# A change to a kernel

A Trainium2 kernel in Tile. Each change is traced through the code before it is run; then its result is given, and at the end why.

## The inputs

From the reference program:

~~~python
D_MODEL = 1024
BATCH = 1
SEQ = 1024
DEPTH = 1
DEC_BATCH = 8
DEC_SEQ = 16
PAST_LEN = 512
CHUNK = 64
Q_BLOCK = 128
A_HEADS = 4
A_QK_DIM = 64
A_V_DIM = 128
A_WIDTH = A_HEADS * A_V_DIM
R_HEADS = 4
R_K_DIM = 128
R_V_DIM = 128
R_WIDTH = R_HEADS * R_V_DIM
D_FF = 2816
CONV_W = 3
N_BUCKETS = 32
MAX_DISTANCE = 128
ROPE_BASE = 10000.0
EPS = 1e-6
NEG_INF = -1e30
kernel_name = 'hymba_diffattn_retnet_convffn_adaln_step'
_first_inputs = setup_inputs
_narrow_inputs = setup_inputs
~~~

The reference program's inputs, by name, type and shape:

~~~text
x_prompt: float32 [1, 1024, 1024]
x_sample: float32 [8, 16, 1024]
cache_k: float32 [1, 8, 512, 4, 128]
cache_v: float32 [1, 8, 512, 4, 128]
state_ret: float32 [1, 8, 4, 128, 128]
state_conv: float32 [1, 8, 2, 5632]
c_prompt: float32 [1, 1024]
c_sample: float32 [8, 1024]
w_ada: float32 [1, 1024, 6144]
b_ada: float32 [1, 6144]
g_mix: float32 [1, 1024]
w_in: float32 [1, 1024, 3584]
lambda_q1: float32 [1, 64]
lambda_k1: float32 [1, 64]
lambda_q2: float32 [1, 64]
lambda_k2: float32 [1, 64]
g_sub_a: float32 [1, 128]
g_sub_r: float32 [1, 128]
w_out: float32 [1, 1024, 1024]
g_ffn: float32 [1, 1024]
w_up: float32 [1, 1024, 5632]
w_conv: float32 [1, 3, 5632]
b_conv: float32 [1, 5632]
w_down: float32 [1, 2816, 1024]
rel_bias: float32 [32, 4]
g_final: float32 [1024]
~~~

## The kernel

This version passes the check below. Parts that the changes do not touch are left out, as marked.

~~~python
from contextlib import ExitStack
import concourse.bass as bass
import concourse.tile as tile
from concourse import mybir
from concourse._compat import with_exitstack
F32 = mybir.dt.float32
F32R = mybir.dt.float32r
BF16 = mybir.dt.bfloat16
ACTF = mybir.ActivationFunctionType
ALU = mybir.AluOpType
AX = mybir.AxisListType
PSUM = bass.MemoryType.PSUM
D = 1024
SEQ = 1024
NB = 8
TD = 16
PAST = 512
NT = 9
NTOK = 1152
NH = 4
DFF = 2816
NFT = DFF // 128
# ... lines 23 to 26 left out
UW = 2 + SEQ + NB * (TD + 2)
YW = UW - 2
C_ID, C_J, C_J16, C_SELD, C_SEL, C_HALF, C_SUM = 0, 128, 256, 384, 512, 768, 770
C_W = 802
# ... lines 31 to 41 stand in the diff
        return tc.tile_pool(name=name, bufs=bufs, **kw)
    def split(hi, lo, src):
        S.copy(hi, src)
        V.tensor_tensor(out=lo, in0=src, in1=hi.bitcast(F32), op=ALU.subtract)
    def mm3(out, sh, sl, mh, ml, first, last):
# ... lines 47 to 54 stand in the diff
    d_x1 = tc.dram_tile([NTOK, D], F32, name="d_x1")
    d_on = tc.dram_tile([NTOK, 512], F32, name="d_on")
    d_b = tc.dram_tile([NH, 384], F32, name="d_b")
    cst = ctx.enter_context(pool("cst"))
    ident_all = cst.tile([128, C_W], F32, name="ident_all")
    nc.sync.dma_start(ident_all, i["cpack"])
    ident = ident_all[:, C_ID:C_ID + 128]
    anti = ident_all[:, C_J:C_J + 128]
    anti16 = ident_all[:, C_J16:C_J16 + 128]
# ... lines 64 to 86 left out
    aux = wst.enter_context(pool("stg", side="right"))
    wp = wst.enter_context(pool("w", side="right"))
    def w4(shape, dt, name):
        return wp.tile(shape, dt, tag="w4", bufs=6, name=name)
    psd = ctx.enter_context(pool("psd", space=PSUM))
    def dn():
        return psd.tile([128, 512], F32, tag="dn", bufs=2, name="dn")
    def tp():
        return psd.tile([128, 4, 128], F32, tag="tp", bufs=2, name="tp")
# ... lines 96 to 100 left out
        V.tensor_scalar(out=r, in0=ss, scalar1=1.0 / dim, scalar2=EPS, op0=ALU.mult, op1=ALU.add)
        G.tensor_tensor(out=r, in0=r, in1=nhalf[:, 0:n], op=ALU.pow)
        return r
    def load_w(base, c, tiles=None):
        a, b = tiles or ([w4([128, 4, 256], F32R, "w") for _ in range(2)] for _ in range(2))
        if len(a) == 1:
            a, b = ([x_[0][:, 0:4], x_[0][:, 4:8]] for x_ in (a, b))
        for q in range(4):
            raw = wp.tile([128, 2, 256], F32, tag="raw", bufs=3, name="raw")
            nc.sync.dma_start(raw, w_in[q * 256:(q + 1) * 256, base + c:base + c + 256]
                              .rearrange("(k p) f -> p k f", p=128))
            sl = slice(q % 2 * 2, q % 2 * 2 + 2)
            split(a[q // 2][:, sl], b[q // 2][:, sl], raw)
        return [(a[k // 4][:, k % 4], b[k // 4][:, k % 4]) for k in range(8)]
    def load_wt(base, c):
        a, b = (w4([128, 8, 128], F32R, "w") for _ in range(2))
        for q in range(2):
            raw = wp.tile([128, 4, 128], F32, tag="raw", bufs=3, name="raw")
            nc.sync.dma_start(raw, w_in[q * 512:(q + 1) * 512, base + c:base + c + 128]
                              .rearrange("(k p) f -> p k f", p=128))
            split(a[:, 4 * q:4 * q + 4], b[:, 4 * q:4 * q + 4], raw)
        return a, b
    def with_extra(pl):
        def f():
            t_ = [pl.tile([128, 4, 256], F32R, tag="wx", bufs=2, name="w") for _ in range(2)]
# ... lines 126 to 141 stand in the diff
        if can() and units[0][2] is None:
            units[0][2] = units[0][0]()
    def later(ns, fn):
        pend.append((prog["now"] + ns, fn))
    def step():
        while pend and pend[0][0] <= prog["now"]:
# ... lines 148 to 169 left out
    def drain(done):
        while prog["done"] < done and (units or prog["cur"]):
            step()
        prog["bal"] = 0.0
    def drain_all():
        while units or prog["cur"]:
# ... lines 176 to 187 stand in the diff
            V.tensor_tensor(out=sg.rearrange("p (a d) -> p a d", d=64), in0=ps_.rearrange("p (a d) -> p a d", d=64),
                            in1=cs[:, 0].unsqueeze(1).to_broadcast([128, 4, 64]), op=ALU.mult)
            V.scalar_tensor_tensor(out=tm[:, :, 0], in0=pv[:, :, 1], scalar=-1.0, in1=sb, op0=ALU.mult, op1=ALU.mult)
            V.tensor_tensor(out=tm[:, :, 1], in0=pv[:, :, 0], in1=sb, op=ALU.mult)
            G.tensor_tensor(out=sg, in0=sg, in1=tm.rearrange("p h a d -> p (h a d)"), op=ALU.add)
        elif pfx == "gr":
            S.activation(out=sg, in_=ps_, func=ACTF.Silu)
        elif t % 2:
            S.copy(sg, ps_)
        else:
            V.tensor_copy(sg, ps_)
        nc.scalar.dma_start(d, sg)
    def dst_of(pfx, c):
        if pfx == "v":
            a, b = i["v_prompt"], i["v_sample"]
# ... lines 203 to 210 stand in the diff
        r = rstd_of(pl, ss, n, 128)
        V.tensor_tensor(out=src, in0=src, in1=r.unsqueeze(2).to_broadcast([128, n, 128]), op=ALU.mult)
# ... lines 213 to 219 stand in the diff
        nc.sync.dma_start(c_sb[1:9], i["c_sample"])
        S.activation(out=c_sb, in_=c_sb, func=ACTF.Silu)
        cT = sp.tile([128, 8, 32], F32, name="cT")
        pt = tp().rearrange("p a b -> p (a b)")[:, 0:256].rearrange("p (k r) -> p k r", k=8)
        for k in range(8):
            T.transpose(pt[:, k], c_sb[:, k * 128:(k + 1) * 128], ident[0:32, 0:32])
# ... lines 226 to 239 left out
        for src, n, dst in ((rows1, 106, cv1), (rows2, 88, cv2), (rows3, 48, cv3)):
# ... lines 241 to 246 left out
        for t in order:
            xt = sp.tile([128, D], F32, tag="x", bufs=3, name="xt")
            nc.sync.dma_start(xt, xrow(t))
            ss = sp.tile([128, 1], F32, tag="ss", bufs=3, name="ss")
            jk = sp.tile([128, D], BF16, tag="jk", bufs=1, name="jk")
# ... lines 252 to 262 left out
        def ada_third(th):
# ... lines 264 to 269 left out
            for k in range(8):
                w_ = []
                for q in range(2):
                    w_.append(sp.tile([128, 1024], F32, tag="wa", bufs=4, name="wa"))
                    c0 = th * 2048 + q * 1024
# ... lines 275 to 288 left out
        w0 = load_w(VA, 0)
        acc = [dn(), dn()] + [ps.tile([128, 512], F32, name=f"acc{a_}") for a_ in range(3)]
        def ada_k(kt):
            wa = []
            for s_ in range(2):
                if kt % 2:
                    w_ = w4([128, 8, 128], F32, "wa")
                else:
                    w_ = sp.tile([128, 8, 128], F32, tag="wa", bufs=4, name="wa")
                c0 = s_ * D + kt * 128
# ... lines 299 to 324 left out
        def acc_k(kt):
            for t in range(NT):
                ps_ = acc[t // 2][:, t % 2 * 256:t % 2 * 256 + 256]
                first = kt == 0 and t % 2 == 0
                T.matmul(ps_, lhsT=hs(hhi, kt, t), rhs=w0[kt][0], start=first, stop=False, skip_group_check=True)
                T.matmul(ps_, lhsT=hs(hhi, kt, t), rhs=w0[kt][1], start=False, stop=False, skip_group_check=True)
                T.matmul(ps_, lhsT=hs(hlo, kt, t), rhs=w0[kt][0], start=False, stop=(kt == 7), skip_group_check=True)
        for kt in range(8):
            ada_k(kt)
            if kt:
                acc_k(kt - 1)
# ... lines 336 to 342 stand in the diff
            nc.sync.dma_start(lv[:, n_], bass.AP(src.tensor, src.offset, [[0, 128], [1, 64]]))
        lp = sp.tile([128, 2, 64], F32, name="lp")
        V.tensor_tensor(out=lp, in0=lv[:, 0::2], in1=lv[:, 1::2], op=ALU.mult)
        ls = sp.tile([128, 2], F32, name="ls")
        V.tensor_reduce(out=ls, in_=lp, op=ALU.add, axis=AX.X)
        S.activation(out=ls, in_=ls, func=ACTF.Exp)
        V.tensor_tensor(out=nlam, in0=ls[:, 1:2], in1=ls[:, 0:1], op=ALU.subtract)
# ... lines 350 to 356 stand in the diff
        pb = ps.tile([128, 512], F32, tag="pa", bufs=1, name="pb")
        T.matmul(pb[0:NH, 0:384], lhsT=rb, rhs=oh, start=True, stop=True)
        bv = sp.tile([NH, 384], F32, name="bv")
        V.tensor_copy(bv, pb[0:NH, 0:384])
        nc.sync.dma_start(d_b, bv)
        pv = ada_third(1)
        put(mB[1], pv, 2)
# ... lines 364 to 370 stand in the diff
        add_dense("vr", VR, 256, wx)
        add_dense("kr", KR, 0)
        drain_all()
    prog["done"] = 0
    man = ExitStack()
    man.enter_context(tc.manual_schedule(engines={mybir.EngineType.PE}))
    with ExitStack() as st:
# ... lines 378 to 382 left out
        def build_nb():
            for h in range(NH):
                hk = ap.tile([128, 256], F32, tag="t2", bufs=2, name="hk")
# ... lines 386 to 402 left out
        def dense_t(nm, h, w_):
# ... lines 404 to 408 left out
            L, H = slice(0, 64), slice(64, 128)
            for blk in range(3):
                n = 384 if blk < 2 else 256
                sl = slice(blk * 384, blk * 384 + n)
                pb = dn()
                for k in range(8):
                    mm3(pb[:, 0:384], a[:, k], b[:, k], hhi[:, k, blk * 384:blk * 384 + 384],
                        hlo[:, k, blk * 384:blk * 384 + 384], k == 0, k == 7)
                    yield 480
                if nm == "q":
                    qs = tl["qs"]
                    for x_, z_, hf in ((L, H, 0), (H, L, 1)):
                        S.activation(out=qs[x_, hf, sl], in_=pb[x_, 0:n], func=ACTF.Copy, scale=0.125)
# ... lines 422 to 430 stand in the diff
                khi, klo = tl["khi"], tl["klo"]
                for x_, z_, hf in ((L, H, 0), (H, L, 1)):
                    S.copy(khi[x_, hf, sl], pb[x_, 0:n])
                    V.tensor_tensor(out=klo[x_, hf, sl], in0=pb[x_, 0:n], in1=khi[x_, hf, sl].bitcast(F32),
                                    op=ALU.subtract)
                    G.tensor_copy(khi[z_, hf, sl], khi[x_, hf, sl])
# ... lines 437 to 482 left out
        def weighted(h, vt, qb, e, sm, pTs):
            if qb % 4 == 0:
                o4s[0] = ap.tile([128, 4, 128], F32, tag="o4", bufs=2, name="o4")
            o4 = o4s[0]
# ... lines 487 to 493 left out
        def heads_out(h, qb, o4):
            p_ = tp()
            for n in range(4):
                T.transpose(p_[:, n], o4[:, n], ident)
            om = ap.tile([128, 512], F32, tag="t2", bufs=2, name="om")
# ... lines 499 to 505 stand in the diff
        def spare():
            return [[ap.tile([128, 8, 256], F32R, tag=z_, bufs=2, name="w")] for z_ in ("khi", "klo")]
# ... lines 508 to 510 left out
        drain(2)
        vt = load_v(0)
# ... lines 513 to 519 stand in the diff
                if qb2 == 0:
# ... lines 521 to 553 stand in the diff
            kcs[b] = dp.tile([128, 4, 512], F32, tag="kc", bufs=2, name="kc")
            nc.sync.dma_start(kcs[b], i["cache_k"][b].rearrange("(n p) f -> p n f", p=128))
        def load_vc(b):
            vc = dp.tile([128, 4, 512], F32, tag="vc", bufs=2, name="vc")
            vn = dp.tile([TD, 512], F32, tag="vn", bufs=1, name="vn")
# ... lines 559 to 575 left out
        def dscore(b, KT):
            s_ = pva.tile([128, 1024], F32, tag="sc", bufs=2, name="sc")
            for (c0, c1) in ((0, 512), (512, 528)):
                for h in range(NH):
                    T.matmul(s_[32 * h:32 * h + 32, c0:c1], lhsT=qbd[:, h, b].rearrange("p a t -> p (a t)"),
                             rhs=KT[:, h, c0:c1], start=True, stop=True, skip_group_check=True)
            sm = dp.tile([128, 4], F32, tag="sm", bufs=3, name="sm")
            nk = PAST + TD
            V.tensor_tensor(out=s_[:, 384:nk], in0=s_[:, 384:nk], in1=nbs, op=ALU.add)
            V.tensor_reduce(out=sm[:, 0:1], in_=s_[:, 0:nk], op=ALU.max, axis=AX.X, negate=True)
# ... lines 586 to 592 stand in the diff
            pT = dp.tile([128, 5, 128], F32, tag="pT", bufs=2, name="pT")
            p_ = tp()
            for n in range(4):
                T.matmul(p_[:, n], lhsT=e[:, n * 128:n * 128 + 128], rhs=dm, start=True, stop=True)
            S.copy(pT[:, 0:4], p_)
# ... lines 598 to 601 left out
        def dout(b, pT):
            if b % 4 == 0:
                o4s[0] = dp.tile([128, 4, 128], F32, tag="o4", bufs=1, name="o4")
            o4 = o4s[0]
            vc, vn = vcs.pop(b)
            po = tp().rearrange("p a b -> p (a b)")
            for n in range(5):
                for h in range(NH):
                    lt = pT[:, n, 32 * h:32 * h + 32] if n < 4 else pT[0:TD, 4, 32 * h:32 * h + 32]
                    rt = vc[:, n, h * 128:h * 128 + 128] if n < 4 else vn[:, h * 128:h * 128 + 128]
                    T.matmul(po[32 * h:32 * h + 32, 0:128], lhsT=lt, rhs=rt, start=(n == 0), stop=(n == 4),
# ... lines 613 to 619 stand in the diff
            for n in range(4):
                T.transpose(p_[:, n], o4[:, n], ident)
            for n in range(4):
                S.activation(out=om[:, :, b - 3 + n],
# ... lines 624 to 636 stand in the diff
            if b < NB:
                if b + 1 < NB:
# ... lines 639 to 650 left out
        while pend:
            fill(500)
        drain(10)
        nc.sync.dma_start(d_m[0:4, :, SEQ:NTOK].rearrange("h p c -> p h c"), om.rearrange("p h b t -> p h (b t)"))
# ... lines 655 to 676 stand in the diff
        G.tensor_tensor(out=on, in0=on, in1=sg, op=ALU.mult)
        return raw, on
    def pro2(raw, on):
        p_ = tp()
        for h in range(NH):
            T.transpose(p_[:, h], on[:, h * 128:(h + 1) * 128], ident)
        S.activation(out=raw[:, 4:8], in_=p_, func=ACTF.Copy, scale=g_sr)
        mh = c1.tile([128, 8, 128], F32R, tag="mh", bufs=2, name="mh")
        ml = c1.tile([128, 8, 128], F32R, tag="ml", bufs=2, name="ml")
# ... lines 686 to 692 stand in the diff
            return pr_.tile([128, 4, 128], F32, tag="r", bufs=4, name="rt")
        rc = rp.tile([128, R_P], F32, name="rc")
        nc.sync.dma_start(rc, i["rpack"][:, 0:R_P])
        stt = rp.tile([128, NH, 128], F32, name="state")
# ... lines 697 to 703 stand in the diff
        lds = {}
        def load_t(t):
            rows = slice(t * 128, (t + 1) * 128)
            ld = {}
            for n_ in ("qr", "kr", "vr"):
                ld[n_] = rp.tile([128, NH, 128], F32, tag="ld" + n_, bufs=2, name="ld")
                nc.sync.dma_start(ld[n_].rearrange("p h d -> p (h d)"), d_r[n_][rows])
            lds[t] = ld["qr"], ld["kr"], ld["vr"]
        def rflip(t):
            q, k, v = lds[t]
            pq = rt()
            for h in range(NH):
                T.transpose(pq[:, h], q[:, h], ident)
            QT = rp.tile([128, NH, 128], F32, tag="QT", bufs=2, name="QT")
            S.copy(QT, pq)
# ... lines 719 to 725 stand in the diff
                T.transpose(pk[:, h], k[:, h], ident)
            KT = rp.tile([128, NH, 128], F32, tag="KT", bufs=2, name="KT")
            S.copy(KT, pk)
            kd = []
            for off in ((R_KP,) if t < 8 else (R_KE, R_KO)):
                x_ = rp.tile([128, NH, 128], F32, tag="QT" if kd else "Kd", bufs=2, name="Kd")
                G.tensor_tensor(out=x_, in0=k, in1=rc[:, off:off + 4].unsqueeze(2).to_broadcast([128, NH, 128]),
                                op=ALU.mult)
                kd.append(x_)
            return QT, KT, qd, kd
        def rscore(t, QT, KT):
            pS = rt()
# ... lines 738 to 744 stand in the diff
            q, k, v = lds.pop(t)
            po = rt().rearrange("p a b -> p (a b)")
            if t < 8:
                for h in range(NH):
                    T.matmul(po[:, h * 128:h * 128 + 128], lhsT=AT[:, h], rhs=v[:, h], start=True, stop=(t == 0))
# ... lines 750 to 785 left out
            os_ = rp.tile([128, NH, 128], F32, tag="os", bufs=2, name="os")
            ss = rp.tile([128, NH], F32, tag="ss", bufs=2, name="ss")
# ... lines 788 to 790 left out
            r = rstd_of(rp, ss, NH, 128)
            V.tensor_tensor(out=os_, in0=pv, in1=r.unsqueeze(2).to_broadcast([128, NH, 128]), op=ALU.mult)
            nc.sync.dma_start(d_on[rows], os_.rearrange("p h e -> p (h e)"))
        sbs = {}
        def load_s(b):
# ... lines 796 to 806 stand in the diff
        for n in range(NT + 1):
            t = seq[n] if n < NT else None
            if n < NT:
                QT, KT, qd, kd = rflip(t)
            fill(RF)
            if last:
                rout(*last)
# ... lines 814 to 823 stand in the diff
            if n < NT:
                last = (t, rscore(t, QT, KT), qd, kd)
            if n == 8:
                ms[0] = pro2(*px)
                px = pro(1)
# ... lines 829 to 863 stand in the diff
            S.activation(out=xn, in_=xt, func=ACTF.Square, accum_out=ss)
            r = rstd_of(c2, ss, 1, D)
            V.tensor_scalar_mul(xn, xt, r)
            hf_ = c2.tile([128, 8, 128], F32, tag="hfc", bufs=1, name="hfc")
            A, B = mA[1], mB[1]
            for q in range(2):
                p_ = ct()
                for k in range(4):
                    T.transpose(p_[:, k], xn[:, (4 * q + k) * 128:(4 * q + k + 1) * 128], ident)
                for k in range(4):
                    kk = 4 * q + k
                    if t < 8:
                        V.tensor_scalar(out=hf_[:, kk], in0=p_[:, k], scalar1=A[:, kk, 0:1], scalar2=B[:, kk, 0:1],
                                        op0=ALU.mult, op1=ALU.add)
                    else:
                        hv = hf_[:, kk].rearrange("p (b t) -> p b t", t=TD)
                        V.tensor_tensor(out=hv, in0=p_[:, k].rearrange("p (b t) -> p b t", t=TD),
                                        in1=A[:, kk, 1:9].unsqueeze(2).to_broadcast([128, NB, TD]), op=ALU.mult)
# ... lines 882 to 936 stand in the diff
            for s in range(2):
                U = fp.tile([128, UW], F32, tag="U", bufs=2, name="U")
                G.memset(U[:, 0:2], 0.0)
                us = U[:, U0:].rearrange("p (b c) -> p b c", c=TD + 2)
                G.tensor_copy(us[:, :, 0:2], scT.rearrange("p (b j) k -> p b j k", j=2)[:, :, :, kts[s]])
# ... lines 942 to 948 stand in the diff
                if blk < 2:
                    S.copy(U[:, 2 + blk * 384:2 + blk * 384 + 384], pb[:, 0:384])
                else:
                    S.copy(U[:, 770:1026], pb[:, 0:256])
                    S.copy(U[:, U0:].rearrange("p (b c) -> p b c", c=TD + 2)[:, :, 2:],
# ... lines 954 to 976 left out
            def new_y():
                ys.append(fp.tile([128, UW], F32, tag="y", bufs=3, name="y"))
# ... lines 979 to 1003 left out
        def load_wd(ft):
            w_ = [w4([128, D], F32R, n_) for n_ in ("wgh", "wgl", "wdh", "wdl")]
            for hf in range(2):
                sl = slice(hf * 512, hf * 512 + 512)
                raw = wp.tile([128, 512], F32, tag="raw", bufs=3, name="raw")
# ... lines 1009 to 1018 left out
        def down(ft):
            gs, ws = [gated.pop(ft)], [load_wd(ft)]
            for t in range(NT):
                for hf in range(2):
                    sl = slice(hf * 512, hf * 512 + 512)
                    p_ = tp().rearrange("p a b -> p (a b)") if hf else dn()
                    down_mm(p_, t, sl, gs, ws)
                    if ft == 0 and t == 8:
                        S.copy(facc[:, t, sl], p_)
# ... lines 1028 to 1042 stand in the diff
        ws = [load_wd(NFT - 2), load_wd(NFT - 1)]
        gtp = gate_f(1)
        x1s = fp.tile([128, D], F32, tag="U", bufs=2, name="x1")
        nc.sync.dma_start(x1s, d_x1[SEQ:NTOK])
        for t in (8, 0, 1, 2, 3, 4, 5, 6, 7):
            f = facc[:, t]
# ... lines 1049 to 1055 stand in the diff
                V.tensor_tensor(out=f[:, sl], in0=f[:, sl], in1=p_, op=ALU.add)
                if t == 8:
                    V.tensor_tensor(out=f[:, sl], in0=f[:, sl], in1=gtp[:, sl], op=ALU.mult)
                    V.tensor_tensor(out=f[:, sl], in0=f[:, sl], in1=x1s[:, sl], op=ALU.add)
            ss = fp.tile([128, 1], F32, tag="ss", bufs=2, name="ss")
            tm = fp.tile([128, D], F32, tag="y", bufs=3, name="tm")
# ... lines 1062 to 1066 left out
        for n in range(7):
# ... lines 1068 to 1070 left out
            sr = fp.tile([128, 128], F32, tag="sr", bufs=1, name="sr")
# ... lines 1072 to 1081 left out
_SHAPES = {"x_prompt": (1024, 1024), "x_sample": (128, 1024), "cache_k": (8, 512, 512), "cache_v": (8, 512, 512),
# ... lines 1083 to 1087 left out
def _consts():
    import math
    import numpy as np
    f = np.float32
    n = np.arange(128)
# ... lines 1093 to 1099 stand in the diff
        if r == 0:
            cp[p, C_SEL:C_SEL + 128] = 1
        elif r <= NB:
            cp[p, C_SEL + 128 + (r - 1) * TD:C_SEL + 128 + r * TD] = 1
    cp[:, C_HALF] = (n // 16) % 2 == 0
    cp[:, C_HALF + 1] = (n // 16) % 2 == 1
    cp[n, C_SUM + n % 32] = 1
    rp = np.zeros((128, R_W), np.float64)
# ... lines 1108 to 1111 left out
    for h in range(NH):
        g = 1.0 - 2.0 ** (-5.0 - h)
        dec = np.where(ii >= jj, g ** np.maximum(ii - jj, 0), 0.0) * sc
# ... lines 1115 to 1128 left out
    rope = np.stack([co, si], 1).astype(f)
# ... lines 1130 to 1133 left out
    oh = (np.arange(32)[:, None] == bucket[None]).astype(f)
    oh[15] -= 1
    return {"cpack": cp, "rpack": rp.astype(f), "rope": rope, "onehot": oh}
def kernel(**inputs):
# ... lines 1138 to 1143 left out
    src = {n: _np.ascontiguousarray(inputs[n]).reshape(s) for n, s in _SHAPES.items()}
# ... lines 1145 to 1150 left out
    for n, _, s in _OUTS:
# ... lines 1152 to 1156 left out
~~~

## The check

Each version is built for the chip and then run in the instruction-level simulator with its race detector on. The run must end, and the outputs must be finite and agree with the reference within bounds. A version can fail by a data race, a semaphore race, a deadlock, NaN or inf, wrong values, a read of memory that it has not written, or a refusal by the build. The simulator fills memory that was never written with NaN and refuses most reads of bytes that still belong to an earlier tile. Tile gives a tile its slot at its first write; tiles of one tag take their slots in the order in which the code first writes them, while other ready work may be reordered; a deadlock over slots is found when the kernel is built.

## Change 1, to the kernel above

~~~diff
--- before.py
+++ after.py
@@ -31,11 +31,9 @@
 R_DP, R_QP, R_KP, R_KE, R_KO, R_DS, R_QE, R_QO = 0, 512, 1024, 1028, 1032, 1036, 1548, 2060
 R_P, R_W = 1036, 2572
 QA, KA, VA, QR, KR, VR, GR = 0, 512, 1024, 1536, 2048, 2560, 3072
-MARKS = []
 @with_exitstack
 def body(ctx: ExitStack, tc: tile.TileContext, i):
     nc = tc.nc
-    mk = lambda l: MARKS.append((int(nc.get_next_instruction_name().split('-')[1]), l))
     V, S, G, T = nc.vector, nc.scalar, nc.gpsimd, nc.tensor
     gam = [1.0 - 2.0 ** (-5.0 - h) for h in range(NH)]
     def pool(name, bufs=1, **kw):
@@ -47,8 +45,7 @@
         T.matmul(out, lhsT=sh, rhs=mh, start=first, stop=False)
         T.matmul(out, lhsT=sh, rhs=ml, start=False, stop=False)
         T.matmul(out, lhsT=sl, rhs=mh, start=False, stop=last)
-    mk('cst')
-    d_qs = tc.dram_tile([NH, 128, 128], F32, name="d_qs")
+    d_qs = tc.dram_tile([128, NH, NB * 2 * TD], F32, name="d_qs")
     d_ks = tc.dram_tile([NH, 128, 128], F32, name="d_ks")
     d_r = {n: tc.dram_tile([NTOK, 512], F32, name="d_" + n) for n in ("qr", "kr", "vr", "gr")}
     d_m = tc.dram_tile([4, 128, NTOK], F32, name="d_m")
@@ -126,16 +123,16 @@
             u_ = [w4([128, 4, 256], F32R, "w") for _ in range(2)]
             return [t_[0], u_[0]], [t_[1], u_[1]]
         return f
-    def dense(pfx, base, c, w_):
+    def dense(pfx, base, c, w_, rope):
         for t in range(NT):
             ps_ = dn()
             for k in range(8):
                 mm3(ps_[:, 0:256], hs(hhi, k, t), hs(hlo, k, t), w_[k][0], w_[k][1], k == 0, k == 7)
                 yield 320
-            evac(pfx, c, t, ps_[:, 0:256])
-    units, pend, prog = [], [], {"cur": None, "bal": 0.0, "now": 0.0, "done": 0, "lim": 99}
+            evac(pfx, c, t, ps_[:, 0:256], rope)
+    units, pend, prog = [], [], {"cur": None, "bal": 0.0, "now": 0.0, "done": 0, "lim": 99, "rope": None}
     def add_dense(pfx, base, c, tiles=None):
-        units.append([lambda: load_w(base, c, tiles and tiles()), lambda w_: dense(pfx, base, c, w_), None])
+        units.append([lambda: load_w(base, c, tiles and tiles()), lambda w_: dense(pfx, base, c, w_, prog["rope"]), None])
     def can():
         return units and prog["done"] + (prog["cur"] is not None) < prog["lim"]
     def prefetch():
@@ -176,12 +173,15 @@
             step()
         while pend:
             pend.pop(0)[1]()
-    def evac(pfx, c, t, ps_):
+    def evac(pfx, c, t, ps_, rope=None):
         d = dst_of(pfx, c)(t)
         sg = aux.tile([128, 256], F32, tag="sg", bufs=3, name="sg")
         if pfx in ("qr", "kr"):
-            cs = aux.tile([128, 2, 64], F32, tag="cs", bufs=2, name="cs")
-            nc.sync.dma_start(cs, i["rope"][t * 128:(t + 1) * 128])
+            if rope is not None:
+                cs = rope[:, t]
+            else:
+                cs = aux.tile([128, 2, 64], F32, tag="cs", bufs=2, name="cs")
+                nc.sync.dma_start(cs, i["rope"][t * 128:(t + 1) * 128])
             tm = aux.tile([128, 2, 2, 64], F32, tag="rot", bufs=2, name="rot")
             pv = ps_.rearrange("p (h a d) -> p h a d", h=2, a=2)
             sb = cs[:, 1].unsqueeze(1).to_broadcast([128, 2, 64])
@@ -203,8 +203,8 @@
             return lambda t: (a[t * 128:(t + 1) * 128, c:c + 256] if t < 8 else b[:, c:c + 256])
         d = d_r[pfx]
         return lambda t: d[t * 128:(t + 1) * 128, c:c + 256]
-    def small_norm(pl, src, n):
-        sq = pl.tile([128, n, 128], F32, tag="t2", bufs=2, name="sq")
+    def small_norm(pl, src, n, bufs=2):
+        sq = pl.tile([128, n, 128], F32, tag="t2", bufs=bufs, name="sq")
         V.tensor_tensor(out=sq, in0=src, in1=src, op=ALU.mult)
         ss = pl.tile([128, n], F32, tag="ssn", bufs=2, name="ssn")
         V.tensor_reduce(out=ss, in_=sq, op=ALU.add, axis=AX.X)
@@ -213,7 +213,6 @@
     with ExitStack() as st:
         ps = st.enter_context(pool("ps0", space=PSUM))
         sp = st.enter_context(pool("start"))
-        mk('start')
         c_sb = sp.tile([32, D], F32, tag="x", bufs=3, name="c_sb")
         V.memset(c_sb, 0.0)
         nc.sync.dma_start(c_sb[0:1], i["c_prompt"])
@@ -336,7 +335,6 @@
         acc_k(7)
         for t in range(NT):
             evac("v", 0, t, acc[t // 2][:, t % 2 * 256:t % 2 * 256 + 256])
-        mk('ada12')
         lv = sp.tile([128, 4, 64], F32, name="lv")
         for n_, nm in enumerate(("lambda_q1", "lambda_k1", "lambda_q2", "lambda_k2")):
             src = i[nm]
@@ -350,7 +348,7 @@
         V.tensor_scalar_add(nlam, nlam, -LAM0)
         V.scalar_tensor_tensor(out=lamcol, in0=ident_all[:, C_HALF + 1:C_HALF + 2], scalar=nlam,
                                in1=ident_all[:, C_HALF:C_HALF + 1], op0=ALU.mult, op1=ALU.add)
-        oh = sp.tile([32, 384], F32, name="oh")
+        oh = sp.tile([128, 512], F32, tag="jk", bufs=1, name="oh")[0:32, 0:384]
         rb = sp.tile([32, NH], F32, name="rb")
         nc.sync.dma_start(oh, i["onehot"])
         nc.sync.dma_start(rb, i["rel_bias"])
@@ -364,7 +362,6 @@
         pv = ada_third(2)
         put(mA[1], pv, 0)
         scale1(mA[1], g_ffn)
-        mk('A0')
         wx = with_extra(sp)
         add_dense("v", VA, 256, wx)
         add_dense("vr", VR, 0)
@@ -422,9 +419,12 @@
                         V.scalar_tensor_tensor(out=qs[z_, hf, sl], in0=pb[x_, 0:n], scalar=0.125,
                                                in1=qs[x_, hf, sl].bitcast(F32), op0=ALU.mult, op1=ALU.subtract)
                     if blk == 2:
-                        st_ = aux.tile([128, 128], F32, tag="ss", bufs=1, name="st_")
-                        S.activation(out=st_, in_=pb[:, 256:384], func=ACTF.Copy, scale=0.125)
-                        nc.scalar.dma_start(d_qs[h], st_)
+                        st_ = aux.tile([128, NB, 2, TD], F32, tag="ss", bufs=1, name="st_")
+                        G.memset(st_, 0.0)
+                        for x_, hf in ((L, 0), (H, 1)):
+                            S.activation(out=st_[x_, :, hf], in_=pb[x_, 256:384].rearrange("p (b t) -> p b t", t=TD),
+                                         func=ACTF.Copy, scale=0.125)
+                        nc.scalar.dma_start(d_qs[:, h], st_.rearrange("p b a t -> p (b a t)"))
                     continue
                 kf = aux.tile([128, 3, 128], F32, tag="kf", bufs=1, name="kf")
                 S.copy(kf.rearrange("p a b -> p (a b)"), pb[:, 0:384])
@@ -499,7 +499,6 @@
             S.activation(out=om, in_=p_.rearrange("p a b -> p (a b)"), func=ACTF.Copy, scale=g_sa)
             nc.sync.dma_start(d_m[h, :, qb // 4 * 512:qb // 4 * 512 + 512], om)
         F1, F3 = 1000, 800
-        mk('qk')
         for h in range(NH):
             add_t("k", KA, h)
             add_t("q", QA, h)
@@ -513,7 +512,6 @@
         cur = (0, vt, 0) + scores(0, kqs[0], 0)
         for n_ in range(8 * NH):
             h, qb = divmod(n_, 8)
-            mk('attn%d' % h)
             nxt = None
             if n_ < 8 * NH - 1:
                 h2, qb2 = divmod(n_ + 1, 8)
@@ -521,33 +519,25 @@
                     drain(2 * h2 + 2)
                     vt = load_v(h2)
                 nxt = (h2, vt, qb2) + scores(h2, kqs[h2], qb2)
-            prog["lim"] = 2 * NH + 9 if n_ >= 22 else (n_ + 2) // 8 * 2 + 4
+            prog["lim"] = 2 * NH + 1 if n_ >= 22 else (n_ + 2) // 8 * 2 + 4
             fill(F1)
             pTs = flip(*cur)
             fill(1300)
             weighted(*cur, pTs)
             fill(F3)
             cur = nxt
+        prog["lim"] = 99
         while pend:
             fill(500)
     with ExitStack() as st:
-        mk('dec')
         dp = st.enter_context(pool("dec"))
         pva = st.enter_context(pool("psb", space=PSUM))
         qbd = dp.tile([128, NH, NB, 2, TD], F32, name="qbd")
-        V.memset(qbd[0:64, :, :, 1], 0.0)
-        V.memset(qbd[64:128, :, :, 0], 0.0)
+        nc.sync.dma_start(qbd.rearrange("p h b a t -> p h (b a t)"), d_qs)
         knT = dp.tile([128, NH, 128], F32, name="knT")
-        for hf in range(2):
-            for h in range(NH):
-                nc.sync.dma_start(qbd[64 * hf:64 * hf + 64, h, :, hf],
-                                  d_qs[h, 64 * hf:64 * hf + 64].rearrange("p (b t) -> p b t", t=TD))
         nc.sync.dma_start(knT, d_ks.rearrange("h p c -> p h c"))
-        hk = dp.tile([128, 144], F32, name="hk")
-        for h in range(NH):
-            for hf in range(2):
-                nc.sync.dma_start(hk[h * 32 + hf * 16:h * 32 + hf * 16 + 16],
-                                  bass.AP(d_b.tensor, d_b.offset + h * 384 + 112, [[1, 16], [1, 144]]))
+        hk = dp.tile([64, 144], F32, name="hk")
+        nc.sync.dma_start(hk, bass.AP(d_b.tensor, d_b.offset + 112, [[384, NH], [1, 16], [1, 144]]))
         om = dp.tile([128, NH, NB, TD], F32, name="om")
         kcs, vcs = {}, {}
         def load_k(b):
@@ -586,7 +576,7 @@
             e = dp.tile([128, nk], F32, tag="e", bufs=2, name="e")
             S.activation(out=e, in_=s_[:, 0:nk], func=ACTF.Exp, bias=sm[:, 0:1], scale=1.0, accum_out=sm[:, 1:2])
             V.reciprocal(out=sm[:, 2:3], in_=sm[:, 1:2])
-            dm = dp.tile([128, 128], F32, tag="dm", bufs=2, name="dm")
+            dm = dp.tile([128, 128], F32, tag="dm", bufs=1, name="dm")
             V.tensor_scalar(out=dm, in0=seld, scalar1=sm[:, 2:3], scalar2=lamcol, op0=ALU.mult, op1=ALU.mult)
             return e, dm
         def dflip2(b, e, dm):
@@ -613,7 +603,7 @@
                              skip_group_check=True)
             V.tensor_copy(o4[:, b % 4], po[:, 0:128])
             if b % 4 == 3:
-                small_norm(dp, o4, 4)
+                small_norm(dp, o4, 4, 1)
                 later(4500, lambda: dec_out(b, o4))
         def dec_out(b, o4):
             p_ = tp()
@@ -624,13 +614,15 @@
                              in_=p_[:, n].rearrange("p (h z t) -> p h z t", h=NH, z=2)[:, :, 0],
                              func=ACTF.Copy, scale=g_sa)
         add_dense("qr", QR, 256, with_extra(dp))
-        DW, DF = 12000, 1000
+        DW, DF = 12000, 800
         add_dense("gr", GR, 0)
         load_k(0)
+        prog["rope"] = dp.tile([128, NT, 2, 64], F32, name="rope")
+        nc.sync.dma_start(prog["rope"], i["rope"].rearrange("(t p) a d -> p t a d", p=128))
         fill(DW)
         nbs = dp.tile([128, 144], F32, name="nbs")
         p_ = tp().rearrange("p a b -> p (a b)")
-        T.matmul(p_[:, 0:144], lhsT=anti16, rhs=hk, start=True, stop=True)
+        T.matmul(p_[:, 0:144], lhsT=anti16[0:64], rhs=hk, start=True, stop=True)
         V.tensor_copy(nbs, p_[:, 0:144])
         last = None
         for b in range(NB + 1):
@@ -655,22 +647,39 @@
     wo_st = ExitStack()
     ca = wo_st.enter_context(pool("ca"))
     woh, wol = [], []
-    def load_wo(pl, hf, rl, nraw):
+    def load_wo(pl, hf, stage, n):
         a = pl.tile([128, 8, 512], F32R, name=f"woh{hf}")
         b = pl.tile([128, 8, 512], F32R, name=f"wol{hf}")
-        for k in range(8):
-            raw = rl.tile([128, 512], F32, tag="raw", bufs=nraw, name="raw")
-            nc.sync.dma_start(raw, i["w_out"][k * 128:(k + 1) * 128, hf * 512:hf * 512 + 512])
-            split(a[:, k], b[:, k], raw)
+        for k in range(0, 8, n):
+            raw = stage(k)
+            nc.sync.dma_start(raw, i["w_out"][k * 128:(k + n) * 128, hf * 512:hf * 512 + 512]
+                              .rearrange("(k p) f -> p k f", p=128))
+            split(a[:, k:k + n], b[:, k:k + n], raw)
         woh.append(a)
         wol.append(b)
     c1_st = ExitStack()
     c1 = None
+    w_up = i["w_up"]
+    def up_w(ft, ss=(0, 1), rl=None):
+        whl = []
+        for s in ss:
+            if s:
+                a, b = (w4([128, 8, 128], F32R, "up") for _ in range(2))
+            else:
+                a, b = (w0.tile([128, 8, 128], F32R, tag="u0", bufs=2, name="up") for _ in range(2))
+            c0 = s * DFF + ft * 128
+            for q in range(2):
+                raw = rl() if rl else wp.tile([128, 4, 128], F32, tag="raw", bufs=3, name="raw")
+                nc.sync.dma_start(raw, w_up[q * 512:(q + 1) * 512, c0:c0 + 128]
+                                  .rearrange("(k p) f -> p k f", p=128))
+                split(a[:, 4 * q:4 * q + 4], b[:, 4 * q:4 * q + 4], raw)
+            whl.append((a, b))
+        return whl
     def pro(t):
         rows = slice(t * 128, (t + 1) * 128)
         raw = c1.tile([128, 8, 128], F32, tag="mraw", bufs=1, name="mraw")
         nc.sync.dma_start(raw[:, 0:4], d_m[:, :, rows].rearrange("k p c -> p k c"))
-        on = c1.tile([128, 512], F32, tag="on", bufs=2, name="on")
+        on = c1.tile([128, 512], F32, tag="on", bufs=1, name="on")
         nc.sync.dma_start(on, d_on[rows])
         sg = c1.tile([128, 512], F32, tag="sgr", bufs=1, name="sgr")
         nc.sync.dma_start(sg, d_r["gr"][rows])
@@ -686,7 +695,6 @@
         split(mh, ml, raw)
         return mh, ml
     with ExitStack() as st:
-        mk('ret')
         rp = st.enter_context(pool("ret"))
         pr_ = st.enter_context(pool("psr", space=PSUM))
         def rt():
@@ -697,7 +705,7 @@
         def c4(off):
             if off < R_P:
                 return rc[:, off:off + 512].rearrange("p (h c) -> p h c", h=NH)
-            c_ = rp.tile([128, NH, 128], F32, tag={R_DS: "os", R_QE: "ldqr", R_QO: "ldkr"}[off], bufs=2, name="c4")
+            c_ = rp.tile([128, NH, 128], F32, tag="Qd" if off == R_QO else "os", bufs=2, name="c4")
             nc.sync.dma_start(c_.rearrange("p h c -> p (h c)"), i["rpack"][:, off:off + 512])
             return c_
         add_dense("gr", GR, 256, with_extra(rp))
@@ -719,7 +727,7 @@
             qd = []
             for off in ((R_QP,) if t < 8 else (R_QE, R_QO)):
                 x_ = rp.tile([128, NH, 128], F32, tag="KT" if qd else "Qd", bufs=2, name="Qd")
-                V.tensor_tensor(out=x_, in0=pq, in1=c4(off), op=ALU.mult)
+                V.tensor_tensor(out=x_, in0=pq, in1=c8[off] if t == 8 else c4(off), op=ALU.mult)
                 qd.append(x_)
             pk = rt()
             for h in range(NH):
@@ -738,7 +746,7 @@
             for h in range(NH):
                 T.matmul(pS[:, h], lhsT=KT[:, h], rhs=QT[:, h], start=True, stop=True)
             AT = rp.tile([128, NH, 128], F32, tag="AT", bufs=1, name="AT")
-            V.tensor_tensor(out=AT, in0=pS, in1=c4(R_DP if t < 8 else R_DS), op=ALU.mult)
+            V.tensor_tensor(out=AT, in0=pS, in1=c4(R_DP) if t < 8 else c8[R_DS], op=ALU.mult)
             return AT
         def rout(t, AT, qd, kd):
             rows = slice(t * 128, (t + 1) * 128)
@@ -796,11 +804,12 @@
             sbs[b] = rp.tile([128, NH, 128], F32, tag="sb", bufs=3, name="sb")
             nc.sync.dma_start(sbs[b], i["state_ret"][b].rearrange("h p e -> p h e"))
         ms = {}
-        RW, RF, RS = 8000, 1300, 1500
+        RW, RF, RS = 10000, 1300, 1400
         seq = [8] + list(range(8))
+        load_t(8)
+        c8 = {off: c4(off) for off in (R_QO, R_QE, R_DS)}
         for b in range(3):
             load_s(b)
-        load_t(8)
         load_t(0)
         fill(RW)
         last = None
@@ -814,10 +823,12 @@
                 if n + 1 < NT:
                     load_t(seq[n + 1])
             if n == 2:
-                load_wo(ca, 0, wp, 3)
-            if n == 7:
+                load_wo(ca, 0, lambda k: wp.tile([128, 1, 512], F32, tag="raw", bufs=3, name="raw"), 1)
+            if n == 6:
                 drain_all()
                 wst.close()
+                w0 = ctx.enter_context(pool("w0", side="right"))
+                scT = w0.tile([128, 16, 44], F32, name="scT")
                 c1 = c1_st.enter_context(pool("c1", side="right"))
                 px = pro(0)
             fill(RF)
@@ -829,35 +840,54 @@
             fill(RF)
     with ExitStack() as st:
         c2 = cp = st.enter_context(pool("cb"))
-        mk('C')
+        load_wo(cp, 1, lambda k: cp.tile([128, 2, 512], F32, tag="xn" if k % 4 else "hfc", bufs=1, name="raw"), 2)
         ms[1] = pro2(*px)
-        load_wo(cp, 1, cp, 2)
-        man.close()
-        psc = st.enter_context(pool("psc", space=PSUM))
+        px = pro(2)
+        psc = ctx.enter_context(pool("psc", space=PSUM))
         def ct():
-            return psc.tile([128, 4, 128], F32, tag="ct", bufs=4, name="ct")
+            return psc.tile([128, 4, 128], F32, tag="up", bufs=4, name="ct")
         def gate(w_):
             g_ = cp.tile([128, D], F32, tag="gtm", bufs=1, name="gtm")
             for j in range(2):
-                p_ = dn()
+                p_ = ct().rearrange("p a b -> p (a b)")
                 T.matmul(p_, lhsT=ident_all[32 * j:32 * j + 32, C_SEL + 128 * w_:C_SEL + 128 * w_ + 128],
                          rhs=ada_sb[1][32 * j:32 * j + 32], start=True, stop=True)
                 S.copy(g_[:, j * 512:j * 512 + 512], p_)
             return g_
+        def load_states():
+            srows = i["state_conv"].rearrange("a (r p) -> (a r) p", p=128)
+            sr = c1.tile([128, 8, 128], F32, tag="mraw", bufs=1, name="sr")
+            nc.sync.dma_start(sr[:, 0:5], srows[0:640].rearrange("(n r) p -> r n p", r=128))
+            nc.sync.dma_start(sr[0:64, 5], srows[640:704])
+            return sr
+        def flip_states(sr):
+            scf = scT.rearrange("p a b -> p (a b)")
+            for n in range(0, 6, 4):
+                p_ = tp()
+                e_ = min(4, 6 - n)
+                for m in range(e_):
+                    z = 64 if n + m == 5 else 128
+                    T.transpose(p_[:, m, 0:z], sr[0:z, n + m], ident[0:z, 0:z])
+                z = min(704 - n * 128, 512)
+                V.tensor_copy(scf[:, n * 128:n * 128 + z], p_.rearrange("p a b -> p (a b)")[:, 0:z])
         def load_x(t):
-            xt = c1.tile([128, D], F32, tag="x", bufs=2, name="xt")
+            xt = c2.tile([128, D], F32, tag="x", bufs=2, name="xt")
             nc.sync.dma_start(xt, xrow(t))
             return xt
-        def main(t, mh, ml, gt, xt, hf):
+        def mains(t, mh, ml, hf):
             p_ = dn()
             for k in range(8):
                 mm3(p_, mh[:, k], ml[:, k], woh[hf][:, k], wol[hf][:, k], k == 0, k == 7)
+            return p_
+        def merge(t, p_, gt, xt, hf):
             sl = slice(hf * 512, hf * 512 + 512)
             tm = c1.tile([128, 512], F32, tag="tm", bufs=2, name="tm")
             V.tensor_tensor(out=tm, in0=p_, in1=gt[:, sl], op=ALU.mult)
             G.tensor_tensor(out=xt[:, sl], in0=xt[:, sl], in1=tm, op=ALU.add)
             if hf:
                 nc.sync.dma_start(d_x1[t * 128:(t + 1) * 128], xt)
+        def main(t, mh, ml, gt, xt, hf):
+            merge(t, mains(t, mh, ml, hf), gt, xt, hf)
         def tail(t, xt):
             ss = c2.tile([128, 1], F32, tag="ss", bufs=2, name="ss")
             xn = c2.tile([128, D], F32, tag="xn", bufs=1, name="xn")
@@ -882,55 +912,43 @@
                         V.tensor_tensor(out=hv, in0=hv,
                                         in1=B[:, kk, 1:9].unsqueeze(2).to_broadcast([128, NB, TD]), op=ALU.add)
             split(hst(hhi, t), hst(hlo, t), hf_)
+        xs = {t: load_x(t) for t in range(2)}
+        p_ = mains(0, *ms[0], 0)
         gt = gate(0)
-        xs = {t: load_x(t) for t in range(2)}
-        for t, hf in ((0, 0), (1, 0), (0, 1), (1, 1)):
+        merge(0, p_, gt, xs[0], 0)
+        for t, hf in ((1, 0), (0, 1)):
             main(t, *ms[t], gt, xs[t], hf)
-        for t in range(2, NT + 2):
-            if t < NT:
-                if t == 8:
-                    gt = gate(1)
-                ms[t] = pro2(*pro(t))
-                xt = load_x(t)
-            tail(t - 2, xs.pop(t - 2))
-            if t < NT:
-                for hf in range(2):
-                    main(t, *ms[t], gt, xt, hf)
-                xs[t] = xt
+        for t in range(1, NT):
+            if t > 1:
+                main(t, *ms[t], gt, xs[t], 0)
+            if t + 1 < NT:
+                ms[t + 1] = pro2(*px)
+                if t == 3:
+                    sr = load_states()
+                elif t + 2 < NT:
+                    px = pro(t + 2)
+            main(t, *ms[t], gt, xs[t], 1)
+            if t == 3:
+                flip_states(sr)
+                px = pro(t + 2)
+            if t == 4:
+                w_first = up_w(0, (0,), lambda: c1.tile([128, 4, 128], F32, tag="tm", bufs=2, name="raw"))
+            if t + 1 == 8:
+                gt = gate(1)
+            tail(t - 1, xs.pop(t - 1))
+            if t + 1 < NT:
+                xs[t + 1] = load_x(t + 1)
+        c1_st.close()
+        wp = ctx.enter_context(pool("w2", side="right"))
+        w_first += up_w(0, (1,))
+        man.close()
+        tail(NT - 1, xs.pop(NT - 1))
     wo_st.close()
-    c1_st.close()
-    wp = ctx.enter_context(pool("w2", side="right"))
     with ExitStack() as st:
-        mk('D')
         fp = st.enter_context(pool("f"))
-        pu_ = st.enter_context(pool("psu", space=PSUM))
         facc = fp.tile([128, NT, D], F32, name="facc")
         tails = fp.tile([128, 18, 44], F32, name="tails")
-        scT = fp.tile([128, 16, 44], F32, name="scT")
-        scf = scT.rearrange("p a b -> p (a b)")
-        srows = i["state_conv"].rearrange("a (r p) -> (a r) p", p=128)
-        for n in range(6):
-            m = min(128, 704 - n * 128)
-            sr = fp.tile([128, 128], F32, tag="sr", bufs=1, name="sr")
-            nc.sync.dma_start(sr[0:m], srows[n * 128:n * 128 + m])
-            p_ = tp()
-            T.transpose(p_[:, 0, 0:m], sr[0:m], ident[0:m, 0:m])
-            V.tensor_copy(scf[:, n * 128:n * 128 + m], p_[:, 0, 0:m])
-        w_up = i["w_up"]
         gated = {}
-        def up_w(ft):
-            whl = []
-            for s in range(2):
-                a = w4([128, 8, 128], F32R, "uph")
-                b = w4([128, 8, 128], F32R, "upl")
-                c0 = s * DFF + ft * 128
-                for q in range(2):
-                    raw = wp.tile([128, 4, 128], F32, tag="raw", bufs=3, name="raw")
-                    nc.sync.dma_start(raw, w_up[q * 512:(q + 1) * 512, c0:c0 + 128]
-                                      .rearrange("(k p) f -> p k f", p=128))
-                    split(a[:, 4 * q:4 * q + 4], b[:, 4 * q:4 * q + 4], raw)
-                whl.append((a, b))
-            return whl
         def up(ft, whl, by_block=False):
             kts = [s * NFT + ft for s in range(2)]
             Us, ys = [], []
@@ -942,7 +960,7 @@
                 Us.append(U)
             def mms(s, blk):
                 U, (a, b) = Us[s], whl[s]
-                pb = pu_.tile([128, 512], F32, tag="up", bufs=4, name="pb")
+                pb = dn() if kts == [0, NFT] and s == 0 and blk < 2 else psc.tile([128, 512], F32, tag="up", bufs=4, name="pb")
                 for k in range(8):
                     mm3(pb[:, 0:384], a[:, k], b[:, k], hhi[:, k, blk * 384:blk * 384 + 384],
                         hlo[:, k, blk * 384:blk * 384 + 384], k == 0, k == 7)
@@ -1028,15 +1046,16 @@
                     else:
                         V.tensor_tensor(out=facc[:, t, sl], in0=facc[:, t, sl], in1=p_, op=ALU.add)
         gtp = gate_f(0)
+        whl = w_first
         for ft in range(NFT - 1):
-            up(ft, up_w(ft))
+            up(ft, whl)
+            whl = up_w(ft + 1)
             if ft == 0:
                 for t in range(8):
                     nc.sync.dma_start(facc[:, t], d_x1[t * 128:(t + 1) * 128])
             else:
                 down(ft - 1)
-        mk('end')
-        up(NFT - 1, up_w(NFT - 1), True)
+        up(NFT - 1, whl, True)
         gfin = fp.tile([128, D], F32, tag="U", bufs=2, name="gfin")
         nc.sync.dma_start(gfin, bass.AP(i["g_final"].tensor, i["g_final"].offset, [[0, 128], [1, D]]))
         gs = [gated.pop(NFT - 2), gated.pop(NFT - 1)]
@@ -1049,7 +1068,7 @@
             for hf in range(2):
                 sl = slice(hf * 512, hf * 512 + 512)
                 if hf:
-                    p_ = pu_.tile([128, 512], F32, tag="up", bufs=4, name="pf")
+                    p_ = psc.tile([128, 512], F32, tag="up", bufs=4, name="pf")
                 else:
                     p_ = dn()
                 down_mm(p_, t, sl, gs, ws)
@@ -1093,7 +1112,9 @@
     cp = np.zeros((128, C_W), f)
     cp[n, C_ID + n] = 1
     cp[n, C_J + 127 - n] = 1
-    cp[n, C_J16 + (n // 16) * 16 + 15 - n % 16] = 1
+    for z in (0, 16):
+        m = n[:64]
+        cp[m, C_J16 + (m // 16) * 32 + z + 15 - m % 16] = 1
     cp[n, C_SELD + (n // 32) * 32 + n % 16] = 1
     for p in range(128):
         r = p % 32
~~~

### Trace

1. Hunks in order.
- `MARKS`/`mk` go. `d_qs` becomes `[128, NH, 256]`.
- `dense`, `evac`, `add_dense` gain `rope`; `prog["rope"]` starts as None. `small_norm` gains `bufs`.
- `oh` moves to tag `jk`. `st_` grows to `[128, NB, 2, TD]`.
- `lim` becomes 9 late in attention, then 99.
- Decode: one DMA for `qbd`, `hk` has 64 rows, `dm` and `t2` get one slot, and a `rope` tile is added.
- `load_wo` stages through a callback. `up_w` moves up and uses pool `w0`. `on` gets one slot.
- Retention: `c8` is preloaded in tags `Qd`/`os`. At `n == 6` the pools `wst` close and `w0`, `c1` open.
- Output phase: `psc` goes on `ctx` and replaces `psu`. The loop is reordered, the states are flipped there, and `man.close()` moves later.
- FFN: `up_w` is prefetched by one. `_consts` rewrites `C_J16`.

2. Query staging. `G.memset(st_, 0.0)` covers the whole tile, then the lower 64 partitions write `st_[x_, :, 0]` and the upper write `st_[x_, :, 1]`, each `[64, 8, 16]`. GpSimd touches only SBUF, and ScalarE reads PSUM. Column order is b, a, t, as in `qbd.rearrange("p h b a t -> p h (b a t)")`. The removed `V.memset` zeros are supplied by this memset. Every byte of `qbd` is written, provided all four heads store, and `add_t("q", QA, h)` runs for four.

3. `hk`. The source is `[[384, NH], [1, 16], [1, 144]]`, so row 16h+i starts at h*384+112+i, the values which were previously stored twice. `C_J16` has ones at row m, column (m//16)*32+z+15-m%16. For m=17 these are columns 46 and 62. Output row 46 is h=1, r=14, and selects hk row 17. Formerly row 46 took hk row 33, which is h=1, i=1: equal. The contraction is `anti16[0:64]` against 64 rows, both at partition 0. The destination is two-dimensional `[64, 144]` and the source three-dimensional with the same 9216 elements in the same order. Whether the builder accepts unequal dims is not settled by any printed line; the Trainium skill does not say. This stays a residual risk.

4. `oh`: 512 fp32 is 2048 bytes, as is `[128, 1024]` BF16 under `jk`. The DMA writes `[0:32, 0:384]`, and the matmul reads exactly that. Closed.

5. Rope. Could `rope[:, t]` be read unwritten? It is loaded whole by `"(t p) a d -> p t a d"` before `fill(DW)`, and the dependency on the DMA is tracked. The generator's `prog["rope"]` is evaluated at its start, so a unit begun earlier gets None and takes the old path. Could a qr unit outlive `dp`? `drain(10)` finishes ten units. How many units precede `qr` 256 rests on lines 508-510, and the number of fills on 639-650, all left out. With `lim` at 9, more dense work is left for decode, and with `DF` at 800 each fill there takes less of it. If `qr` 256 were unfinished, `load_t(8)` would read rows not yet written. The printed lines do not decide this.

6. Decode slots. `dm` has one slot: the write for b+1 waits for the `dflip2(b)` matmuls that read dm(b). Those matmuls need `e`, `dm` and `p_`, none of which needs dm(b+1). No cycle appears from the printed parts. `t2` has one slot, used once per four batches, and released by the reduce.

7. Retention constants. `c8` takes R_QO in `Qd`, R_QE and R_DS in the two `os` slots. At n=0, `rflip(8)` puts qd[0] in the second `Qd` slot and qd[1] in `KT`; R_DS is read in `rscore(8)`. At n=1 qd for t=0 takes R_QO's slot, whose reader is done in `rflip(8)`; `os_` of `rout(8)` takes R_QE's, read at the same place. At n=2 qd reuses qd[0] of t=8, read by `rout(8)` at n=1, earlier on PE. Closed without a deadlock.

8. Closing `wst` at n=6. `drain_all()` empties the units, so later fills have no dense work. `load_wo(ca, ...)` ran at n=2 using the old `wp`. `pro(0)` reads `d_on` rows of t=0, written by `rout(0)` at n=2. The name `w0` first held weights for `acc_k`, whose last call is `acc_k(7)`; rebinding it later harms nothing.
Size: c1 is now 4+2+2+8+8+4 = 28 KiB plus w0 at 8 + 2.75; the former c1 with `x` and a second `on` was 38. Growth is under 1 KiB.

9. Output loop. `mh` has two slots: ms[0], ms[1]. Before the loop, tile 0 is done in both halves and tile 1 in half 0. At t=1, `ms[2] = pro2(*px)` takes ms[0]'s slot, all of whose readers precede. At t=3: half 0 of 3, ms[4], `load_states` in `mraw` after pro2(4) read it, half 1, then `flip_states` and pro(5). At t=7: ms[8], and t+2=9 loads nothing. At t=8 both halves run. `on` with one slot is safe since each `pro` follows the preceding `pro2`.
`x` has two slots: at t=1 tail(0) precedes load_x(2). `gate(1)` comes at t=7 after the last merge of a prompt tile, and before main(8).

10. PE order stays manual here. `mains(0)` holds one `dn` bank, then gate matmuls use `psc`, then merge frees it: no circular wait. `psd` has 4 banks and `psc` 4, total 8; tag `up` has 4 slots in every use. `psr` was closed first.

11. States. 704 rows are 5*128+64; the second group copies 192 columns, exactly 128 plus 64 transposed. Nothing unwritten is copied. `scT` lives in `w0`, which survives to the FFN.

12. `load_wo(cp, 1, ...)` uses 4 KiB `[128, 2, 512]` raws alternating `hfc` and `xn`, the sizes of the later tiles. Source `(k p) f -> p k f` gives `[128, 2, 512]`. Good.

13. FFN weights. `up_w(0, (0,), ...)` uses `u0` and c1's `tm` raws, so the closed `wp` is untouched; `up_w(0, (1,))` follows the rebinding of `wp`. `w2` opens after `c1_st.close()`, on top of `w0`. At ft=1: pair 1 is read by up(1), pair 2 is loaded, then `load_wd(0)` takes four. After up(1) six suffice. `u0` for ft+1 waits only on up(ft). The final `up(NFT-1, whl, True)` gets up_w(21). Where `w2` opens, `cb` and `w2` overlap (w2 at 30 KiB replaces c1 at 28); the full total depends on lines 64-86.

14. Weighing. No printed access is unordered or unwritten. The riskiest new access is the rope/qr data surviving decode; next is the dimension mismatch at `hk`, then space in decode and the output phase. Each would depend on unseen lines or builder behaviour. The reuse of `mraw` by `sr` is closed by the order `ms[t + 1] = pro2(*px)` before `load_states()`. The forecast is a pass.

Verdict before the run: it passes the check (chance of passing: 73 in 100).

### Result

The version passed the check.

## Why change 1 passed

A near version deadlocked:

~~~text
DeadlockException: Deadlock detected!
Tile xt_7990 (needed by I-7991, InstDMACopy from kernel.py::884) is waiting for a slot of tag 'x' of pool 'cb' (bufs=2); all of that tag's slots are held by xt_7759, xt_7876.
Tile on_7918 (needed by I-7919, InstDMACopy from kernel.py::692) is waiting for a slot of tag 'on' (without tag= or offset=, a tile's tag is its name) of pool 'c1' (bufs=1); all of that tag's slots are held by on_7801.
Tile sr_7835 (needed by I-7836, InstDMACopy from kernel.py::871) is waiting for a slot of tag 'mraw' of pool 'c1' (bufs=1); all of that tag's slots are held by mraw_7799.
[cut]
~~~

From that version to this one (the hunks that bear on the fault; 15 others are left out):

~~~diff
--- before.py
+++ after.py
@@ -866,9 +855,11 @@
                 S.copy(g_[:, j * 512:j * 512 + 512], p_)
             return g_
-        def flip_states():
+        def load_states():
             srows = i["state_conv"].rearrange("a (r p) -> (a r) p", p=128)
             sr = c1.tile([128, 8, 128], F32, tag="mraw", bufs=1, name="sr")
             nc.sync.dma_start(sr[:, 0:5], srows[0:640].rearrange("(n r) p -> r n p", r=128))
             nc.sync.dma_start(sr[0:64, 5], srows[640:704])
+            return sr
+        def flip_states(sr):
             scf = scT.rearrange("p a b -> p (a b)")
             for n in range(0, 6, 4):
@@ -927,9 +924,12 @@
             if t + 1 < NT:
                 ms[t + 1] = pro2(*px)
-                if t + 2 < NT:
+                if t == 3:
+                    sr = load_states()
+                elif t + 2 < NT:
                     px = pro(t + 2)
             main(t, *ms[t], gt, xs[t], 1)
             if t == 3:
-                flip_states()
+                flip_states(sr)
+                px = pro(t + 2)
             if t == 4:
                 w_first = up_w(0, (0,), lambda: c1.tile([128, 4, 128], F32, tag="tm", bufs=2, name="raw"))
~~~

The place that could most easily have broken is tag `mraw` of pool `c1`, which has one slot (`bufs=1`). It is shared by `pro`'s `mraw` and by the state rows `sr`. The engine PE is under `tc.manual_schedule`, so its instructions keep the order in which the code issues them.

In the near version at t=3, `px = pro(t + 2)` filled `mraw` for tile 5 before `flip_states()` asked for `sr`. That `mraw` is released only after `pro2` of tile 5, whose `T.transpose` calls come at t=4, behind the transposes of `sr` on PE. `sr` waits for `mraw`, `mraw` waits for PE, and PE waits for `sr`. The message names this: `sr_7835` waits for the slot held by `mraw_7799`. `on_7918` (held by `on_7801`) and `xt_7990` are likely later waits behind the same PE point.

This version calls `sr = load_states()` at t=3 in place of `pro(5)`, right after `pro2` of tile 4, the last reader of the previous `mraw`. `px = pro(t + 2)` follows `flip_states(sr)`, so `sr` is consumed before tile 5's `mraw` is first written. The deciding rule comes from the code (one slot, manual PE order), and the message confirms the slot wait; the lines shown of it do not name the PE order.

On a chip. No chip run of this version is shown, and a pass in the simulator leaves that open.

The trace in hindsight. The forecast was right. Step 9 decided it: it gives the working order at t=3, `load_states`, half 1, "then flip_states and pro(5)", but does not show the cycle the opposite order makes.

Step 14 is false where `mraw` reuse is "closed by the order `ms[t + 1] = pro2(*px)` before `load_states()`". The near version also runs that `pro2` before taking `sr` and deadlocked; what closes it is that `sr` is taken before `pro(5)`, which the `elif` and the later `px = pro(t + 2)` bring about.

The pass settles, for this build and simulator, step 3's doubt over unequal DMA dimensions, the space totals, and whether `qr` 256 finishes in time. Steps 5, 6 and 13 rested partly on left-out lines.

To carry over. When a new tile borrows a one-slot tag under a manual engine order, list that tag's first writes and last readers in code order. Check that no earlier holder is released only by an instruction queued behind the new tile's reader on that engine.
